# A change to a kernel

A Trainium2 kernel in Tile for eight cores. Each change is traced through the code before it is run; then its result is given, and at the end why.

## The inputs

From the reference program:

~~~python
D_MODEL = 2048
BATCH = 1
SEQ = 256
DEPTH = 1
CTX_LEN = 256
GRID_W = 64
GLA_HEADS = 4
GLA_V_WIDTH = D_MODEL // 2
GLA_K_WIDTH = GLA_V_WIDTH // 2
GLA_HEAD_K = GLA_K_WIDTH // GLA_HEADS
GLA_HEAD_V = GLA_V_WIDTH // GLA_HEADS
GLA_GATE_RANK = 16
GLA_GATE_TEMP = 16.0
GLA_CHUNK = 64
HY_WIDTH = D_MODEL // 2
HY_EMB_DIM = 33
HY_FILTER_HIDDEN = 64
HY_N_INNER = 2
HY_FAST_DECAY = 0.3
HY_SLOW_DECAY = 1.5
HY_DECAY_TARGET = 1e-2
FFN_HIDDEN = ((8 * D_MODEL // 3 + 255) // 256) * 256
NORM_EPS = 1e-6
IN_SIZES = (GLA_K_WIDTH, GLA_K_WIDTH, GLA_V_WIDTH, GLA_GATE_RANK, GLA_GATE_RANK,
            GLA_V_WIDTH, 3 * HY_WIDTH, 2 * D_MODEL)
IN_WIDTH = sum(IN_SIZES)
IN_OFFSETS = tuple(sum(IN_SIZES[:i + 1]) for i in range(len(IN_SIZES) - 1))
CTX_COL_START = IN_SIZES[0]
CTX_COL_END = sum(IN_SIZES[:5])
kernel_name = "hybrid_gla_hyena_dit_layer"
~~~

The reference program's inputs, by name, type and shape, before any split over the cores:

~~~text
x: bfloat16 [1, 256, 2048]
c: bfloat16 [1, 2048]
ctx: bfloat16 [1, 256, 2048]
c_ctx: bfloat16 [2048]
w_ada: bfloat16 [1, 2048, 12288]
b_ada: bfloat16 [1, 12288]
norm_pre_mix: bfloat16 [1, 2048]
norm_post_mix: bfloat16 [1, 2048]
norm_pre_ffn: bfloat16 [1, 2048]
norm_post_ffn: bfloat16 [1, 2048]
w_in: bfloat16 [1, 2048, 10272]
gla_wg_f: bfloat16 [1, 16, 512]
gla_bg_f: bfloat16 [1, 512]
gla_wg_b: bfloat16 [1, 16, 512]
gla_bg_b: bfloat16 [1, 512]
gla_norm: bfloat16 [1, 256]
hy_short_w: bfloat16 [1, 3, 3072]
hy_short_b: bfloat16 [1, 3072]
hy_emb_w: bfloat16 [1, 33, 64]
hy_emb_b: bfloat16 [1, 64]
hy_mlp_w: bfloat16 [1, 2, 64, 64]
hy_mlp_b: bfloat16 [1, 2, 64]
hy_freq: bfloat16 [1, 3, 64]
hy_out_w: bfloat16 [1, 64, 2048]
hy_skip: bfloat16 [1, 1024]
p_gla: bfloat16 [1, 1024, 2048]
p_hy: bfloat16 [1, 1024, 2048]
w_out: bfloat16 [1, 2048, 2048]
ffn_gate: bfloat16 [1, 2048, 5632]
ffn_up: bfloat16 [1, 2048, 5632]
ffn_down: bfloat16 [1, 5632, 2048]
~~~

## The kernel

This version passes the check below. Parts that the changes do not touch are left out, as marked.

~~~python
import math
import ml_dtypes
import numpy as np
from concourse import bass, mybir
AF = mybir.ActivationFunctionType
OP = mybir.AluOpType
BF = mybir.dt.bfloat16
F32 = mybir.dt.float32
EPS = 1e-6
RING = ("core_a", "core_b", "hbm")
def input_shard_spec():
    return {
        "p_gla": (None, None, RING),
        "p_hy": (None, None, RING),
        "w_out": (None, RING, None),
        "ffn_gate": (None, None, RING),
        "ffn_up": (None, None, RING),
        "ffn_down": (None, RING, None),
    }
CB_ID, CB_ONE, CB_C, CB_S, CB_ST = 0, 128, 256, 768, 1280
CB_MF, CB_MB, CB_3F, CB_3B, CB_LF, CB_LB = 1792, 2048, 2304, 2432, 2560, 2688
CB_N = 2816
def const_bf16():
    cb = np.zeros((128, CB_N), np.float32)
# ... lines 25 to 52 left out
def const_f32():
    cf = np.zeros((128, 16), np.float32)
    t = np.linspace(0.0, 1.0, 256, dtype=np.float32).reshape(2, 128).T
    cf[:, 0:2] = -t
    cf[:, 2:4] = 1.0
    cf[0, 2] = 0.0
    sc = np.full((256,), 2.0 / 512, np.float32)
    sc[0] = 1.0 / 512
    cf[:, 4:6] = sc.reshape(2, 128).T
    sc[0] = 0.0
    cf[:, 6:8] = sc.reshape(2, 128).T
    cf[0, 8] = 1.0 / 512
    return cf
def const_z():
    L = 256
    t = np.linspace(0.0, 1.0, L, dtype=np.float32)[:, None]
    w = (2.0 * math.pi / L) * np.arange(L, dtype=np.float32)[:, None]
    fr = np.linspace(1e-4, 15, 16, dtype=np.float32)[None, :]
    z = np.concatenate([t, np.cos(fr * w), -np.sin(fr * w)], axis=-1)
    return np.ascontiguousarray(z.T.astype(np.float32))
def const_delta():
    return np.abs(np.linspace(math.log(0.3) / 1e-2, math.log(1.5) / 1e-2, 1024, dtype=np.float32)).reshape(1, 1024)
def kernel(tc, ins, outs):
    nc = tc.nc
    V, A, G, T, S = nc.vector, nc.scalar, nc.gpsimd, nc.tensor, nc.sync
# ... lines 78 to 88 left out
    ):
        def P(shape, dt=F32, name="pt"):
            return ps.tile(shape, dt, tag="pt", name=name)
        def W():
            return wp.tile([128, 16, 256], BF, tag="w8", name="w8")
        def Q(name):
            return qp.tile([128, 5632], BF, tag="q", name=name)
        def X(name):
            return xp.tile([128, 2048], BF, tag="x", name=name)
        def B1(shape, dt=BF, name="b1"):
            return b1p.tile(shape, dt, tag="b", name=name)
        def T2(shape, dt=F32, name="t2"):
            return t2p.tile(shape, dt, tag="t", name=name)
        queued = []
        def bulk(out, in_, depth=3):
            i = S.dma_start(out=out, in_=in_)
            if len(queued) >= depth:
                tc.add_manual_dep(i.ins, queued[-depth].ins.name,
                                  mybir.DependencyInfo(mybir.DependencyClass.Sync, mybir.DependencyReason.DATA),
                                  reason="few bulk loads in flight")
            queued.append(i)
        def wload(src):
            t = W()
            for k in (0, 8):
                bulk(t[:, k:k + 8, :], src[:, k:k + 8, :])
            return t
        r0 = sb.tile([128, 8, 8], F32, name="r0")
        r0b = sb.tile([128, 8, 8], F32, name="r0b")
        rx = sb.tile([128, 8, 512], BF, name="rx")
        rc = sb.tile([128, 8, 512], BF, name="rc")
        r1 = sb.tile([128, 8, 512], BF, name="r1")
        def halves(t):
            f = t[:].rearrange("p a b -> p (a b)")
            return [f[:, a * 2048:(a + 1) * 2048].rearrange("p (s n) -> p s n", s=8) for a in range(2)]
        r2, r3, r5 = halves(rc), halves(rx), halves(r1)
        r4 = r2
        with tc.collective(replica_groups=groups, sems=14, shared_outs=[r0[:], r0b[:], rx[:], rc[:], r1[:]]) as cc:
            sems = iter(cc.sems)
            def allgather(dst, src):
                k = next(sems)
                n = cc.remote_dma_broadcast_einops(dst, src, remote_sem=k, repeat="R p f -> S p R f")
                cc.wait_inc(k, n, acquire=[dst])
            def alltoall(dst, src):
                k = next(sems)
                n = cc.remote_dma_broadcast_einops(dst, src, remote_sem=k, rearrange="R p S f -> S p R f")
                cc.wait_inc(k, n, acquire=[dst])
            cst = sb.tile([32, 128], BF, name="cst")
            A.dma_start(out=cst[0:16, :], in_=ins["c"][0].rearrange("(r d) -> r d", d=128))
            A.dma_start(out=cst[16:32, :], in_=ins["c_ctx"][:].rearrange("(r d) -> r d", d=128))
            cbt = nc.inline_tensor(const_bf16(), name="cb_tab")
            cb = sb.tile([128, CB_N], BF, name="cb")
# ... lines 140 to 142 left out
            hyw = sb.tile([64, 64 * 3], BF, name="hyw")
            hyr = sb.tile([8, 64], BF, name="hyr")
            cf = sb.tile([128, 16], F32, name="cf")
            zt = sb.tile([33, 256], F32, name="zt")
# ... lines 147 to 161 left out
            def load_ada(j):
                return wload(wa[:, :, bass.ds(spid * 256 + j * 2048, 256)])
            ada = {0: load_ada(0), 1: load_ada(1)}
            rows = lambda ap: ap.rearrange("(r d) -> r d", d=128)
            va = sb.tile([32, 128], BF, name="va")
            vst = sb.tile([128, 128], BF, name="vst")
# ... lines 168 to 170 left out
            wlr = sb.tile([128, 16, 32], BF, name="wlr")
            bulk(wlr[:], wi[:, :, 2048:2080])
            bulk(cb[:, CB_MF:], cbt[:, CB_MF:])
            w0 = W()
            for n, off in ((0, sh * 128 + st * 5152 + st * sh * 128), (1, sh * 128 + 512 + st * 4768 + st * sh * 128)):
                for k in (0, 8):
                    bulk(w0[:, k:k + 8, n * 128:(n + 1) * 128], wi[:, k:k + 8, bass.ds(off, 128)])
            bulk(cb[:, 256:CB_MF], cbt[:, 256:CB_MF])
            w2 = wload(wi[:, :, bass.ds(sh * 256 + 2080 + st * 2048, 256)])
            wm = [wload(wi[:, :, bass.ds(spid * 256 + 6176 + i * 2048, 256)]) for i in range(2)]
            wpj = W()
            bulk(wpj[:, 0:8, :], ins["p_gla"][0].rearrange("(k p) n -> p k n", p=128))
            bulk(wpj[:, 8:16, :], ins["p_hy"][0].rearrange("(k p) n -> p k n", p=128))
            ident = cb[:, CB_ID:CB_ID + 128]
            ones = cb[:, CB_ONE:CB_ONE + 128]
            Ct = cb[:, CB_C:CB_C + 512].rearrange("p (s f) -> p s f", s=2)
            Sp = cb[:, CB_S:CB_S + 512].rearrange("p (s f) -> p s f", s=2)
            St = cb[:, CB_ST:CB_ST + 512].rearrange("p (s f) -> p s f", s=2)
            epst = sb.tile([128, 1], F32, name="epst")
# ... lines 190 to 193 left out
            cT = sb.tile([128, 16, 2], BF, name="cT")
# ... lines 195 to 197 left out
            rs = sb.tile([64, 4], F32, name="rs")
# ... lines 199 to 213 left out
            hywf = sb.tile([64, 192], F32, name="hywf")
# ... lines 215 to 218 left out
            hbf = sb.tile([64, 8], F32, name="hbf")
            V.tensor_copy(hbf[:, 0:6], pb[:, 0:6])
            hprev = zt
            MAGIC = 12582912.0
            def mlp(i, hprev):
# ... lines 224 to 232 left out
                hnext = T2([64, 256]) if i < 2 else sb.tile([64, 256], BF, name="hd2")
# ... lines 234 to 240 left out
            vta = sb.tile([128, 28], F32, name="vta")
            V.tensor_copy(vta[:], pva[:])
            pm = P([128, 8])
            m0 = sb.tile([128, 8], F32, name="m0")
            for j in range(2):
                for h in range(2):
                    c0 = (j * 2 + h) * 2
                    for k in range(16):
                        T.matmul(pm[:, c0:c0 + 2], lhsT=ada[j][:, k, h * 128:(h + 1) * 128], rhs=cT[:, k, :], start=k == 0, stop=k == 15)
            V.tensor_tensor(m0[:].rearrange("p (a c) -> p a c", c=2), pm[:].rearrange("p (a c) -> p a c", c=2),
                            vta[:, 16:20].unsqueeze(2).broadcast_to([128, 4, 2]), OP.add)
            allgather(r0[:], m0[:])
            G.dma_start(out=cf[:], in_=nc.inline_tensor(const_f32(), name="cf_tab")[:, :])
            for i, k in enumerate(["norm_post_mix", "norm_pre_ffn", "norm_post_ffn"]):
                G.dma_start(out=vst[i * 16:(i + 1) * 16, :], in_=rows(ins[k][0]))
            G.dma_start(out=vst[48:50, :], in_=rows(ins["gla_norm"][0]))
# ... lines 257 to 260 left out
            wg = sb.tile([33, 256], BF, name="wg")
# ... lines 262 to 265 left out
            outw = sb.tile([64, 512], BF, name="outw")
            G.dma_start(out=outw[:].rearrange("p (a n) -> p a n", a=2), in_=ins["hy_out_w"][0].rearrange("k (a n) -> k a n", a=2)[:, :, bass.ds(gh * 256, 256)])
            delta = sb.tile([128, 256], F32, name="delta")
# ... lines 269 to 271 left out
            hmask = sb.tile([128, 1], BF, name="hmask")
            G.dma_start(out=hmask[:], in_=nc.inline_tensor(hmt.astype(ml_dtypes.bfloat16), name="hm_tab")[bass.ds(gpid, 1), :].broadcast_to([128, 1]))
            allgather(rc[:], sc[:].rearrange("p k t -> p (k t)"))
            hprev = mlp(1, hprev)
            def warm(n):
                pt = P([128, 512])
                for _ in range(n):
                    T.matmul(pt[:], lhsT=ident, rhs=ada[0][:, 0:2, :].rearrange("p a b -> p (a b)"), start=True, stop=True)
            warm(8)
            pv = P([128, 128], BF)
            T.transpose(pv[:, 0:76], vst[0:76, :], ident[0:76, 0:76])
            vt = sb.tile([128, 76], F32, name="vt")
            V.tensor_copy(vt[:], pv[:, 0:76])
            pxm = P([128, 16, 32], BF)
            for k in range(16):
                T.transpose(pxm[:, k, :], xm[0:32, k * 128:(k + 1) * 128], ident[0:32, 0:32])
            x2 = sb.tile([128, 16, 32], F32, name="x2")
            V.tensor_copy(x2[:], pxm[:])
            r0v = r0[:].rearrange("p s (j k c) -> p j c s k", j=2, k=2)
            amod = sb.tile([128, 2, 16], F32, name="amod")
            smod = sb.tile([128, 2, 16], F32, name="smod")
# ... lines 293 to 300 left out
            def load_ffn(g, a):
                t = Q("wgu")[:].rearrange("p (k n) -> p k n", k=16)
                for k in (0, 8):
                    bulk(t[:, k:k + 8, :], fw[a][:, k:k + 8, g * 352:(g + 1) * 352])
                return t
            wgu = [[load_ffn(0, 0), load_ffn(0, 1)], None]
            def modulate(dst, src, c):
                v = src[:].rearrange("p s (k a t) -> p k a s t", k=16, a=2)
                for k in range(16):
                    o = dst[:, k, :].rearrange("p (a s t) -> p a s t", a=2, s=8)
                    if c == 1 and k % 3 == 1:
                        G.tensor_scalar(o, v[:, k], amod[:, c, k:k + 1], smod[:, c, k:k + 1], OP.mult, OP.add)
                    elif k % 3 == 2:
                        A.activation(o, v[:, k], AF.Identity, scale=amod[:, c, k:k + 1], bias=smod[:, c, k:k + 1])
                    else:
                        V.tensor_scalar(o, v[:, k], amod[:, c, k:k + 1], smod[:, c, k:k + 1], OP.mult, OP.add)
# ... lines 317 to 319 left out
            lr_tok = sb.tile([128, 4, 32], BF, name="lr_tok")
            def lr_z(first, h):
                pz = P([128, 64])
                for t in range(2):
                    for k in range(16):
                        T.matmul(pz[:, t * 32:t * 32 + 32], lhsT=h[:, k, t * 128:(t + 1) * 128], rhs=wlr[:, k, :], start=k == 0, stop=k == 15)
                V.tensor_copy(lr_tok[:, first:first + 2, :], pz[:].rearrange("p (t n) -> p t n", t=2))
            def gates_in(first, lrT):
                pl = P([32, 256], BF)
                for t in range(2):
                    T.transpose(pl[:, t * 128:(t + 1) * 128], lr_tok[:, first + t, :], ident)
                V.tensor_copy(lrT[0:32, :], pl[:])
            def gates_out(la, lrT):
                pg = P([128, 512])
                for t in range(2):
                    T.matmul(pg[:, t * 256:(t + 1) * 256], lhsT=lrT[:, t * 128:(t + 1) * 128], rhs=wg[:], start=True, stop=True)
                ab = T2([128, 512])
                A.activation(ab[:], pg[:], AF.Abs)
                A.activation(ab[:], ab[:], AF.Exp, scale=-1.0)
                A.activation(ab[:], ab[:], AF.Ln, bias=1.0)
                V.scalar_tensor_tensor(la[:].rearrange("p a b -> p (a b)"), pg[:], 0.0, ab[:], OP.min, OP.subtract)
            la_x = B1([128, 2, 256])
            la_c = B1([128, 2, 256])
            lrT_x = sb.tile([33, 256], BF, name="lrT_x")
            lrT_c = sb.tile([33, 256], BF, name="lrT_c")
            G.memset(lrT_x[:], 1.0)
            G.memset(lrT_c[:], 1.0)
            def ztile(w, c0, out):
                for k in range(16):
                    T.matmul(out, lhsT=w[:, k, c0:c0 + 128], rhs=hx[:, k, :], start=k == 0, stop=k == 15)
            def conv(dst, src, part, i):
                w = lambda tap: vt[:, 50 + tap * 6 + part * 2 + i:51 + tap * 6 + part * 2 + i]
                A.activation(dst, src, AF.Identity, scale=w(1), bias=vt[:, 68 + 2 * part + i:69 + 2 * part + i])
                d3 = dst.rearrange("p (r t) -> p r t", t=64)
                s3 = src.rearrange("p (r t) -> p r t", t=64)
                V.scalar_tensor_tensor(d3[:, :, 1:64], s3[:, :, 0:63], w(0), d3[:, :, 1:64], OP.mult, OP.add)
                V.scalar_tensor_tensor(d3[:, :, 0:63], s3[:, :, 1:64], w(2), d3[:, :, 0:63], OP.mult, OP.add)
            def sigmoid(dst, src, shape):
                tmp = T2([128] + shape[1:])[0:shape[0]]
                A.activation(tmp, src, AF.Abs)
                A.activation(tmp, tmp, AF.Exp, scale=-1.0)
                A.activation(tmp, tmp, AF.Ln, bias=1.0)
                V.scalar_tensor_tensor(tmp, src, 0.0, tmp, OP.min, OP.subtract)
                A.activation(dst, tmp, AF.Exp)
            v_tok = sb.tile([128, 2, 256], BF, name="v_tok")
            v_c = B1([128, 2, 256])
            k_c = sb.tile([128, 2, 128], BF, name="k_c")
            def v_z(h, dst, t):
                pz = P([128, 256])
                for k in range(16):
                    T.matmul(pz[:], lhsT=h[:, k, t * 128:(t + 1) * 128], rhs=w1[:, k, :], start=k == 0, stop=k == 15)
                A.copy(dst[:, t, :], pz[:])
            def k_z(t):
                pz = P([128, 128])
                for k in range(16):
                    T.matmul(pz[:], lhsT=hc[:, k, t * 128:(t + 1) * 128], rhs=w0[:, k, 128:256], start=k == 0, stop=k == 15)
                A.copy(k_c[:, t, :], pz[:])
            qs = sb.tile([128, 256], BF, name="qs")
            kb = sb.tile([128, 256], BF, name="kb")
# ... lines 379 to 385 left out
            lr_z(2, hc)
            pz0 = P([128, 2, 256])
            ztile(w0, 0, pz0[:, 0, :])
            gates_in(2, lrT_c)
# ... lines 390 to 393 left out
            for i in range(2):
                conv(cv21[:, 0, i, :], pz0[:, i, :], 2, i)
# ... lines 396 to 400 left out
            eb = [sb.tile([128, 256], BF, name=f"eb{d}") for d in range(2)]
# ... lines 402 to 415 left out
            kst = sb.tile([128, 4, 128], BF, name="kst")
# ... lines 417 to 419 left out
            for d in range(2):
                for lst, a, b, nm in ((qd, qs, eq, "qd"), (kd, kb, ek, "kd"), (qb, qs, eb, "qb")):
                    t = sb.tile([128, 256], BF, name=f"{nm}{d}") if nm == "qb" else B1([128, 256])
                    V.tensor_tensor(t[:], a[:], b[d][:], OP.mult)
                    lst.append(t)
            pz2 = P([128, 2, 256])
            ztile(w2, 0, pz2[:, 0, :])
# ... lines 427 to 439 left out
            sT = sb.tile([128, 4, 128], BF, name="sT")
# ... lines 441 to 449 left out
            for i in range(2):
                conv(cv21[:, 1, i, :], pz2[:, i, :], 1, i)
            u = B1([128, 2, 256])
            G.tensor_tensor(u[:], cv21[:, 0], cv21[:, 1], OP.mult)
            dec = T2([128, 2, 256])
            for i in range(2):
                A.activation(dec[:, i, :], delta[:], AF.Exp, scale=cf[:, i:i + 1])
            hs = B1([128, 2, 256])
            hd = B1([128, 2, 256])
            for i in range(2):
                ph = P([128, 512])
                T.matmul(ph[:], lhsT=hprev[:, i * 128:(i + 1) * 128], rhs=outw[:], start=True, stop=True)
                hfs = T2([128, 256])
                V.tensor_tensor(hfs[:], ph[:, 0:256], dec[:, i, :], OP.mult)
                hbs = T2([128, 256])
                V.scalar_tensor_tensor(hbs[:], ph[:, 256:512], cf[:, 2 + i:3 + i], dec[:, i, :], OP.mult, OP.mult)
                G.tensor_tensor(hs[:, i, :], hbs[:], hfs[:], OP.add)
                G.tensor_tensor(hd[:, i, :], hbs[:], hfs[:], OP.subtract)
            k_z(0)
# ... lines 469 to 474 left out
            k_z(1)
            sg = T2([128, 2, 256])
            sigmoid(sg[:], pz2[:], [128, 2, 256])
            for dv in range(2):
                V.scalar_tensor_tensor(sg[:, dv, :], pz2[:, dv, :], vt[:, 48 + dv:49 + dv], sg[:, dv, :], OP.mult, OP.mult)
# ... lines 480 to 487 left out
            cv0 = X("cv0")[:, 0:1024].bitcast(F32).rearrange("p (i t) -> p i t", i=2)
            px = P([128, 2, 256], BF)
            for i in range(2):
                for t in range(2):
                    T.transpose(px[:, i, t * 128:(t + 1) * 128], v_tok[:, t, i * 128:(i + 1) * 128], ident)
            fa = sb.tile([128, 2, 256], BF, name="fa")
            fb = sb.tile([128, 2, 256], BF, name="fb")
            fc = sb.tile([128, 2, 256], BF, name="fc")
            for f in range(2):
                pf = P([128, 2, 256])
                for i in range(2):
                    T.matmul(pf[:, 0, :], lhsT=Ct[:, i, f * 128:(f + 1) * 128], rhs=hs[:, i, :], start=i == 0, stop=i == 1)
                for i in range(2):
                    T.matmul(pf[:, 1, :], lhsT=Sp[:, i, f * 128:(f + 1) * 128], rhs=hd[:, i, :], start=i == 0, stop=i == 1)
                A.mul(fa[:, f, :], pf[:, 0, :], cf[:, 4 + f:5 + f])
                V.tensor_scalar(fc[:, f, :], pf[:, 0, :], cf[:, 6 + f:7 + f], None, OP.mult)
                A.mul(fb[:, f, :], pf[:, 1, :], cf[:, 6 + f:7 + f])
            pf = P([128, 256])
            for i in range(2):
                T.matmul(pf[:], lhsT=Sp[:, i, 0:128], rhs=hs[:, i, :], start=i == 0, stop=i == 1)
            V.scalar_tensor_tensor(fc[:, 0, :], pf[:], cf[:, 8:9], fc[:, 0, :], OP.mult, OP.add)
            for i in range(2):
                conv(cv0[:, i, :], px[:, i, :], 0, i)
            kw = B1([128, 4, 128])
            for d in range(2):
                V.tensor_tensor(kw[:, 2 * d:2 * d + 2, :], k_c[:], ew[:, 2 * d:2 * d + 2, :], OP.mult)
            v_z(hc, v_c, 0)
            y4 = X("y4")[:].rearrange("p (a f t) -> p a f t", a=4, f=2)
            V.tensor_tensor(y4[:, 0], ur[:], fa[:], OP.mult)
            V.tensor_tensor(y4[:, 1], vi[:], fb[:], OP.mult)
            V.tensor_tensor(y4[:, 0], y4[:, 0], y4[:, 1], OP.add)
            V.tensor_tensor(y4[:, 2], vi[:], fc[:], OP.mult)
            V.tensor_tensor(y4[:, 3], ur[:], fb[:], OP.mult)
            V.tensor_tensor(y4[:, 2], y4[:, 2], y4[:, 3], OP.subtract)
            v_z(hc, v_c, 1)
            py = P([128, 2, 256])
            for i in range(2):
                for n, (src, tab) in enumerate(((0, Ct), (2, St))):
                    for f in range(2):
                        T.matmul(py[:, i, :], lhsT=y4[:, src, f, i * 128:(i + 1) * 128], rhs=tab[:, f, :], start=n == 0 and f == 0, stop=n == 1 and f == 1)
            ps0 = P([128, 2, 256])
            for d in range(2):
                for t in range(2):
                    T.matmul(ps0[:, d, :], lhsT=kw[:, 2 * d + t, :], rhs=v_c[:, t, :], start=t == 0, stop=t == 1)
            state = [[None] * 4, [None] * 4]
            order = [[0, 1, 2, 3], [3, 2, 1, 0]]
            for d in range(2):
                t = sb.tile([128, 256], BF, name=f"st{d}0")
                V.tensor_copy(t[:], ps0[:, d, :])
                state[d][order[d][0]] = t
            for n in range(3):
                for d in range(2):
# ... lines 540 to 544 left out
                    t = sb.tile([128, 256], BF, name=f"st{d}{n + 1}")
                    V.scalar_tensor_tensor(t[:], state[d][c][:], eb[d][:, last:last + 1], pkv[:], OP.mult, OP.add)
                    state[d][nx] = t
            yh = B1([128, 2, 256])
            for i in range(2):
                V.scalar_tensor_tensor(cv21[:, 0, i, :], u[:, i, :], vt[:, 74 + i:75 + i], py[:, i, :], OP.mult, OP.add)
            V.tensor_tensor(yh[:], cv21[:, 0], cv0, OP.mult)
# ... lines 552 to 562 left out
            osq = B1([128, 2, 256])
# ... lines 564 to 571 left out
            s1 = sb.tile([128, 2, 256], BF, name="s1")
# ... lines 573 to 594 left out
            m1 = sb.tile([128, 8], F32, name="m1")
            md = sb.tile([128, 4, 16], F32, name="md")
# ... lines 597 to 599 left out
            def mod2(js):
                pm2 = P([128, 8])
                lo, hi = (js[0] - 2) * 2, (js[-1] - 1) * 2
                for j in js:
                    for h in range(2):
                        c0 = (j - 2) * 2 + h
                        for k in range(16):
                            T.matmul(pm2[:, c0:c0 + 1], lhsT=ada[j][:, k, h * 128:(h + 1) * 128], rhs=cT[:, k, 0:1], start=k == 0, stop=k == 15)
                V.tensor_tensor(m1[:, lo:hi], pm2[:, lo:hi], vta[:, 20 + lo:20 + hi], OP.add)
                allgather(r0b[:, :, lo:hi], m1[:, lo:hi])
            r1v = r1[:].rearrange("p s (a t) -> p s a t", a=2)
            def merge(a):
                tk = slice(a * 128, (a + 1) * 128)
                gate = []
                for i in range(2):
                    pg = P([128, 2, 128])
                    for q in range(2):
                        for k in range(16):
                            T.matmul(pg[:, q, :], lhsT=wm[i][:, k, q * 128:(q + 1) * 128], rhs=hx[:, k, tk], start=k == 0, stop=k == 15)
                    t = sb.tile([128, 2, 128], BF, name=f"gate{a}{i}")
                    sigmoid(t[:], pg[:], [128, 2, 128])
                    gate.append(t)
                return gate
# ... lines 623 to 635 left out
            def reduce_out(rhs, lhs, nk, dst, between=None):
                snd = snp.tile([128, 8, 16, 16], BF, tag="snd", name="snd")
                for c in range(0, 16, 4):
                    pt = P([128, 4, 128])
                    for i in range(4):
                        for k in range(nk):
                            T.matmul(pt[:, i, :], lhsT=lhs(k, c + i), rhs=rhs(k), start=k == 0, stop=k == nk - 1)
                    o = snd[:, :, c:c + 4, :].rearrange("p s c t -> p c s t")
                    i_ = pt[:].rearrange("p c (s t) -> p c s t", s=8)
                    if c == 4 and between:
                        between()
                    if c % 8 == 0:
                        V.tensor_copy(o, i_)
                    else:
                        A.copy(o, i_)
                alltoall(dst, snd[:].rearrange("p s c t -> p s (c t)"))
            def reduce_in(r):
                pt = P([128, 256])
                for s in range(8):
                    T.matmul(pt[:], lhsT=ident, rhs=r[:, s, :], start=s == 0, stop=s == 7)
                return pt[:].rearrange("p (c t) -> p c t", c=16)
            def rstd(src):
                sq = B1([128, 16, 16])
                A.activation(sq[:], src, AF.Square)
                pt = P([128, 16])
                for k in range(16):
                    T.matmul(pt[:], lhsT=ones, rhs=sq[:, k, :], start=k == 0, stop=k == 15)
                r = T2([128, 16])
                A.activation(r[:], pt[:], AF.Ln, scale=1.0 / 2048, bias=epst[:])
                A.activation(r[:], r[:], AF.Exp, scale=-0.5)
                return r[:].unsqueeze(1).broadcast_to([128, 16, 16])
            bc = lambda a: md[:, a, :].unsqueeze(2).broadcast_to([128, 16, 16])
            def mid(a):
                xa = x2[:, :, a * 16:(a + 1) * 16]
                py = reduce_in(r2[a])
                yield
                ra = rstd(py)
                t1 = T2([128, 16, 16])
                V.tensor_tensor(t1[:], py, bc(0), OP.mult)
                V.tensor_tensor(t1[:], t1[:], ra, OP.mult)
                V.tensor_tensor(xa, xa, t1[:], OP.add)
                yield
                rb = rstd(xa)
                t2 = T2([128, 16, 16])
                V.tensor_tensor(t2[:], xa, bc(2), OP.mult)
                V.tensor_tensor(t2[:], t2[:], rb, OP.mult)
                h2 = B1([128, 16, 16])
                V.tensor_tensor(h2[:], t2[:], bc(1), OP.add)
                allgather(r3[a], h2[:].rearrange("p c t -> p (c t)"))
            act = [[sb.tile([128, 3, 128], BF, name=f"act{a}{g}") for g in range(2)] for a in range(2)]
            def gate_up(a, gm):
                g, m = gm // 3, gm % 3
                r3v = r3[a].rearrange("p s (c t) -> p c s t", c=16)
                n = 128 if m < 2 else 96
                pt = P([128, 2, 128])
                for i in range(2):
                    for k in range(16):
                        T.matmul(pt[0:n, i, :], lhsT=wgu[g][i][:, k, m * 128:m * 128 + n], rhs=r3v[:, k], start=k == 0, stop=k == 15)
                sil = T2([128, 128])
                sigmoid(sil[0:n, :], pt[0:n, 0, :], [n, 128])
                V.tensor_tensor(sil[0:n, :], sil[0:n, :], pt[0:n, 0, :], OP.mult)
                V.tensor_tensor(act[a][g][0:n, m, :], sil[0:n, :], pt[0:n, 1, :], OP.mult)
            def down(a):
                reduce_out(lambda k: act[a][k // 3][0:kn[k], k % 3, :], lambda k, c: wd[k // 2][0:kn[k], k % 2, c * 128:(c + 1) * 128], 6, r4[a])
            def last(a):
                xa = x2[:, :, a * 16:(a + 1) * 16]
                py = reduce_in(r4[a])
                ra = rstd(py)
                t1 = T2([128, 16, 16])
                V.tensor_tensor(t1[:], py, bc(3), OP.mult)
                V.tensor_tensor(t1[:], t1[:], ra, OP.mult)
                ob = B1([128, 2, 128])
                V.tensor_tensor(ob[:].rearrange("p g (t c) -> p c g t", c=8), xa.rearrange("p (c g) t -> p c g t", g=2),
                                t1[:].rearrange("p (c g) t -> p c g t", g=2), OP.add)
                po = P([128, 2, 128], BF)
                for g in range(2):
                    T.transpose(po[:, g, :], ob[:, g, :], ident)
                so = B1([128, 2, 128])
                V.tensor_copy(so[:], po[:])
                allgather(r5[a], so[:].rearrange("p g d -> p (g d)"))
            def store(a):
                ov = outs[0][0, a * 128:(a + 1) * 128, :].rearrange("(s t) (c n) -> (t c) s n", s=8, c=8)
                (S, A)[a].dma_start(out=ov, in_=r5[a])
# ... lines 719 to 722 left out
            V.scalar_tensor_tensor(mdv(2), rbv[:, 2], 1.0, vv2(16), OP.add, OP.mult)
            def out_proj(a, m, between=None):
                reduce_out(lambda k: m[:, k, :], lambda k, c: wov[:, k, c * 128:(c + 1) * 128], 2, r2[a], between)
            for mg in project(0, gate_a):
# ... lines 727 to 735 left out
            out_proj(1, mg, lambda: next(m0, None))
# ... lines 737 to 739 left out
            for n in range(12):
                gate_up(n // 6, n % 6)
                if n in (1, 2, 3):
                    next(m1_, None)
            down(0)
            down(1)
            last(0)
            last(1)
# ... lines 748 to 750 left out
~~~

## The check

Each version is built for the chip and then run in the instruction-level simulator with its race detector on. The run must end, and the outputs must be finite and agree with the reference within bounds. A version can fail by a data race, a semaphore race, a deadlock, NaN or inf, wrong values, a read of memory that it has not written, or a refusal by the build. The simulator fills memory that was never written with NaN and refuses most reads of bytes that still belong to an earlier tile. Tile gives a tile its slot at its first write; tiles of one tag take their slots in the order in which the code first writes them, while other ready work may be reordered; a deadlock over slots is found when the kernel is built. The race detector takes semaphore waits and drains, with what follows from them, as order. Queue order serves between TensorE's matmuls and transposes, except in the row-tile case below; on another engine it does not order a compute instruction's write after an earlier compute instruction's read, whatever the distance. It also counts as data races, when nothing orders them, two engines on one PSUM bank and 32-partition quadrant, reads included; two matmuls from different row tiles of one tiling mode into one bank and quadrant; and two Pool instructions in which different Q7 cores both read or both write the same 16 partitions, the cores being counted from each operand's start partition. A wait on an engine's compute instruction covers its earlier compute instructions. Most reads of SBUF or PSUM bytes last written under another tensor's name are refused, padding included.

## Change 1, to the kernel above

~~~diff
--- before.py
+++ after.py
@@ -100,13 +100,16 @@
         def T2(shape, dt=F32, name="t2"):
             return t2p.tile(shape, dt, tag="t", name=name)
         queued = []
-        def bulk(out, in_, depth=3):
+        def bulk(out, in_, depth=3, after=None):
             i = S.dma_start(out=out, in_=in_)
             if len(queued) >= depth:
                 tc.add_manual_dep(i.ins, queued[-depth].ins.name,
                                   mybir.DependencyInfo(mybir.DependencyClass.Sync, mybir.DependencyReason.DATA),
                                   reason="few bulk loads in flight")
             queued.append(i)
+            if after is not None:
+                tc.add_manual_dep(i.ins, after.ins.name, mybir.DependencyInfo(mybir.DependencyClass.Sync, mybir.DependencyReason.DATA),
+                                  reason="an exchange goes first")
         def wload(src):
             t = W()
             for k in (0, 8):
@@ -170,17 +173,6 @@
             w1 = wload(wi[:, :, bass.ds(sh * 256 + 1024 + st * 2080, 256)])
             wlr = sb.tile([128, 16, 32], BF, name="wlr")
             bulk(wlr[:], wi[:, :, 2048:2080])
-            bulk(cb[:, CB_MF:], cbt[:, CB_MF:])
-            w0 = W()
-            for n, off in ((0, sh * 128 + st * 5152 + st * sh * 128), (1, sh * 128 + 512 + st * 4768 + st * sh * 128)):
-                for k in (0, 8):
-                    bulk(w0[:, k:k + 8, n * 128:(n + 1) * 128], wi[:, k:k + 8, bass.ds(off, 128)])
-            bulk(cb[:, 256:CB_MF], cbt[:, 256:CB_MF])
-            w2 = wload(wi[:, :, bass.ds(sh * 256 + 2080 + st * 2048, 256)])
-            wm = [wload(wi[:, :, bass.ds(spid * 256 + 6176 + i * 2048, 256)]) for i in range(2)]
-            wpj = W()
-            bulk(wpj[:, 0:8, :], ins["p_gla"][0].rearrange("(k p) n -> p k n", p=128))
-            bulk(wpj[:, 8:16, :], ins["p_hy"][0].rearrange("(k p) n -> p k n", p=128))
             ident = cb[:, CB_ID:CB_ID + 128]
             ones = cb[:, CB_ONE:CB_ONE + 128]
             Ct = cb[:, CB_C:CB_C + 512].rearrange("p (s f) -> p s f", s=2)
@@ -247,9 +239,20 @@
                     c0 = (j * 2 + h) * 2
                     for k in range(16):
                         T.matmul(pm[:, c0:c0 + 2], lhsT=ada[j][:, k, h * 128:(h + 1) * 128], rhs=cT[:, k, :], start=k == 0, stop=k == 15)
-            V.tensor_tensor(m0[:].rearrange("p (a c) -> p a c", c=2), pm[:].rearrange("p (a c) -> p a c", c=2),
+            sent = V.tensor_tensor(m0[:].rearrange("p (a c) -> p a c", c=2), pm[:].rearrange("p (a c) -> p a c", c=2),
                             vta[:, 16:20].unsqueeze(2).broadcast_to([128, 4, 2]), OP.add)
             allgather(r0[:], m0[:])
+            bulk(cb[:, CB_MF:], cbt[:, CB_MF:], after=sent)
+            w0 = W()
+            for n, off in ((0, sh * 128 + st * 5152 + st * sh * 128), (1, sh * 128 + 512 + st * 4768 + st * sh * 128)):
+                for k in (0, 8):
+                    bulk(w0[:, k:k + 8, n * 128:(n + 1) * 128], wi[:, k:k + 8, bass.ds(off, 128)])
+            bulk(cb[:, 256:CB_MF], cbt[:, 256:CB_MF])
+            w2 = wload(wi[:, :, bass.ds(sh * 256 + 2080 + st * 2048, 256)])
+            wm = [wload(wi[:, :, bass.ds(spid * 256 + 6176 + i * 2048, 256)]) for i in range(2)]
+            wpj = W()
+            bulk(wpj[:, 0:8, :], ins["p_gla"][0].rearrange("(k p) n -> p k n", p=128))
+            bulk(wpj[:, 8:16, :], ins["p_hy"][0].rearrange("(k p) n -> p k n", p=128))
             G.dma_start(out=cf[:], in_=nc.inline_tensor(const_f32(), name="cf_tab")[:, :])
             for i, k in enumerate(["norm_post_mix", "norm_pre_ffn", "norm_post_ffn"]):
                 G.dma_start(out=vst[i * 16:(i + 1) * 16, :], in_=rows(ins[k][0]))
@@ -277,16 +280,7 @@
                 pt = P([128, 512])
                 for _ in range(n):
                     T.matmul(pt[:], lhsT=ident, rhs=ada[0][:, 0:2, :].rearrange("p a b -> p (a b)"), start=True, stop=True)
-            warm(8)
-            pv = P([128, 128], BF)
-            T.transpose(pv[:, 0:76], vst[0:76, :], ident[0:76, 0:76])
-            vt = sb.tile([128, 76], F32, name="vt")
-            V.tensor_copy(vt[:], pv[:, 0:76])
-            pxm = P([128, 16, 32], BF)
-            for k in range(16):
-                T.transpose(pxm[:, k, :], xm[0:32, k * 128:(k + 1) * 128], ident[0:32, 0:32])
-            x2 = sb.tile([128, 16, 32], F32, name="x2")
-            V.tensor_copy(x2[:], pxm[:])
+            warm(6)
             r0v = r0[:].rearrange("p s (j k c) -> p j c s k", j=2, k=2)
             amod = sb.tile([128, 2, 16], F32, name="amod")
             smod = sb.tile([128, 2, 16], F32, name="smod")
@@ -347,13 +341,13 @@
             def ztile(w, c0, out):
                 for k in range(16):
                     T.matmul(out, lhsT=w[:, k, c0:c0 + 128], rhs=hx[:, k, :], start=k == 0, stop=k == 15)
-            def conv(dst, src, part, i):
+            def conv(dst, src, part, i, E=V):
                 w = lambda tap: vt[:, 50 + tap * 6 + part * 2 + i:51 + tap * 6 + part * 2 + i]
                 A.activation(dst, src, AF.Identity, scale=w(1), bias=vt[:, 68 + 2 * part + i:69 + 2 * part + i])
                 d3 = dst.rearrange("p (r t) -> p r t", t=64)
                 s3 = src.rearrange("p (r t) -> p r t", t=64)
-                V.scalar_tensor_tensor(d3[:, :, 1:64], s3[:, :, 0:63], w(0), d3[:, :, 1:64], OP.mult, OP.add)
-                V.scalar_tensor_tensor(d3[:, :, 0:63], s3[:, :, 1:64], w(2), d3[:, :, 0:63], OP.mult, OP.add)
+                E.scalar_tensor_tensor(d3[:, :, 1:64], s3[:, :, 0:63], w(0), d3[:, :, 1:64], OP.mult, OP.add)
+                E.scalar_tensor_tensor(d3[:, :, 0:63], s3[:, :, 1:64], w(2), d3[:, :, 0:63], OP.mult, OP.add)
             def sigmoid(dst, src, shape):
                 tmp = T2([128] + shape[1:])[0:shape[0]]
                 A.activation(tmp, src, AF.Abs)
@@ -383,6 +377,15 @@
             gates_in(0, lrT_x)
             v_z(hx, v_tok, 1)
             gates_out(la_x, lrT_x)
+            pv = P([128, 128], BF)
+            T.transpose(pv[:, 0:76], vst[0:76, :], ident[0:76, 0:76])
+            vt = sb.tile([128, 76], F32, name="vt")
+            V.tensor_copy(vt[:], pv[:, 0:76])
+            pxm = P([128, 16, 32], BF)
+            for k in range(16):
+                T.transpose(pxm[:, k, :], xm[0:32, k * 128:(k + 1) * 128], ident[0:32, 0:32])
+            x2 = sb.tile([128, 16, 32], F32, name="x2")
+            V.tensor_copy(x2[:], pxm[:])
             lr_z(2, hc)
             pz0 = P([128, 2, 256])
             ztile(w0, 0, pz0[:, 0, :])
@@ -391,8 +394,6 @@
             ztile(w0, 128, pz0[:, 1, :])
             A.copy(kb[:], pz0[:, 1, :])
             gates_out(la_c, lrT_c)
-            for i in range(2):
-                conv(cv21[:, 0, i, :], pz0[:, i, :], 2, i)
             pk = P([128, 2, 128], BF)
             for t in range(2):
                 T.transpose(pk[:, t, :], kb[:, t * 128:(t + 1) * 128], ident)
@@ -413,6 +414,10 @@
                 for t in range(2):
                     T.matmul(p3[:, d * 2 + t, :], lhsT=cb[:, (CB_3F, CB_3B)[d]:(CB_3F, CB_3B)[d] + 128], rhs=la_x[:, t, d * 128:(d + 1) * 128], start=True, stop=True)
             A.activation(e3[:], p3[:], AF.Exp, scale=1.0 / 16)
+            for i in range(2):
+                conv(cv21[:, 0, i, :], pz0[:, i, :], 2, i)
+            pz2 = P([128, 2, 256])
+            ztile(w2, 0, pz2[:, 0, :])
             kst = sb.tile([128, 4, 128], BF, name="kst")
             for d in range(2):
                 V.tensor_tensor(kst[:, 2 * d:2 * d + 2, :], pk[:], e3[:, 2 * d:2 * d + 2, :], OP.mult)
@@ -422,8 +427,20 @@
                     t = sb.tile([128, 256], BF, name=f"{nm}{d}") if nm == "qb" else B1([128, 256])
                     V.tensor_tensor(t[:], a[:], b[d][:], OP.mult)
                     lst.append(t)
-            pz2 = P([128, 2, 256])
-            ztile(w2, 0, pz2[:, 0, :])
+            dec = T2([128, 2, 256])
+            for i in range(2):
+                A.activation(dec[:, i, :], delta[:], AF.Exp, scale=cf[:, i:i + 1])
+            hs = B1([128, 2, 256])
+            hd = B1([128, 2, 256])
+            for i in range(2):
+                ph = P([128, 512])
+                T.matmul(ph[:], lhsT=hprev[:, i * 128:(i + 1) * 128], rhs=outw[:], start=True, stop=True)
+                hfs = T2([128, 256])
+                V.tensor_tensor(hfs[:], ph[:, 0:256], dec[:, i, :], OP.mult)
+                hbs = T2([128, 256])
+                V.scalar_tensor_tensor(hbs[:], ph[:, 256:512], cf[:, 2 + i:3 + i], dec[:, i, :], OP.mult, OP.mult)
+                G.tensor_tensor(hs[:, i, :], hbs[:], hfs[:], OP.add)
+                G.tensor_tensor(hd[:, i, :], hbs[:], hfs[:], OP.subtract)
             pw = P([128, 4, 128])
             for d in range(2):
                 tri = cb[:, (CB_LF, CB_LB)[d]:(CB_LF, CB_LB)[d] + 128]
@@ -447,36 +464,36 @@
                 m = cb[:, (CB_MF, CB_MB)[d] + 128:(CB_MF, CB_MB)[d] + 256]
                 for t in range(2):
                     V.copy_predicated(sT[:, 2 * d + t, :], m.bitcast(mybir.dt.uint16), psc[:, 2 * d + t, :])
+            k_z(0)
+            k_z(1)
             for i in range(2):
                 conv(cv21[:, 1, i, :], pz2[:, i, :], 1, i)
             u = B1([128, 2, 256])
-            G.tensor_tensor(u[:], cv21[:, 0], cv21[:, 1], OP.mult)
-            dec = T2([128, 2, 256])
-            for i in range(2):
-                A.activation(dec[:, i, :], delta[:], AF.Exp, scale=cf[:, i:i + 1])
-            hs = B1([128, 2, 256])
-            hd = B1([128, 2, 256])
-            for i in range(2):
-                ph = P([128, 512])
-                T.matmul(ph[:], lhsT=hprev[:, i * 128:(i + 1) * 128], rhs=outw[:], start=True, stop=True)
-                hfs = T2([128, 256])
-                V.tensor_tensor(hfs[:], ph[:, 0:256], dec[:, i, :], OP.mult)
-                hbs = T2([128, 256])
-                V.scalar_tensor_tensor(hbs[:], ph[:, 256:512], cf[:, 2 + i:3 + i], dec[:, i, :], OP.mult, OP.mult)
-                G.tensor_tensor(hs[:, i, :], hbs[:], hfs[:], OP.add)
-                G.tensor_tensor(hd[:, i, :], hbs[:], hfs[:], OP.subtract)
-            k_z(0)
+            V.tensor_tensor(u[:], cv21[:, 0], cv21[:, 1], OP.mult)
+            kw = B1([128, 4, 128])
+            for d in range(2):
+                V.tensor_tensor(kw[:, 2 * d:2 * d + 2, :], k_c[:], ew[:, 2 * d:2 * d + 2, :], OP.mult)
+            v_z(hc, v_c, 0)
             pu = P([128, 2, 256], BF)
             for t in range(2):
                 for i in range(2):
                     T.transpose(pu[:, t, i * 128:(i + 1) * 128], u[:, i, t * 128:(t + 1) * 128], ident)
             uT = B1([128, 2, 256])
             V.tensor_copy(uT[:], pu[:])
-            k_z(1)
-            sg = T2([128, 2, 256])
-            sigmoid(sg[:], pz2[:], [128, 2, 256])
-            for dv in range(2):
-                V.scalar_tensor_tensor(sg[:, dv, :], pz2[:, dv, :], vt[:, 48 + dv:49 + dv], sg[:, dv, :], OP.mult, OP.mult)
+            v_z(hc, v_c, 1)
+            ps0 = P([128, 2, 256])
+            for d in range(2):
+                for t in range(2):
+                    T.matmul(ps0[:, d, :], lhsT=kw[:, 2 * d + t, :], rhs=v_c[:, t, :], start=t == 0, stop=t == 1)
+            cv0 = X("cv0")[:].bitcast(F32).rearrange("p (a i t) -> p a i t", a=2, i=2)
+            px = P([128, 2, 256], BF)
+            for i in range(2):
+                for t in range(2):
+                    T.transpose(px[:, i, t * 128:(t + 1) * 128], v_tok[:, t, i * 128:(i + 1) * 128], ident)
+            A.copy(cv0[:, 1], px[:])
+            for i in range(2):
+                conv(cv0[:, 0, i, :], cv0[:, 1, i, :], 0, i, G)
+            cv0 = cv0[:, 0]
             ur = B1([128, 2, 256])
             vi = B1([128, 2, 256])
             for dst, tab in ((ur, Ct), (vi, Sp)):
@@ -485,50 +502,6 @@
                     for i in range(2):
                         T.matmul(pf[:, f, :], lhsT=tab[:, i, f * 128:(f + 1) * 128], rhs=uT[:, i, :], start=i == 0, stop=i == 1)
                 A.copy(dst[:], pf[:])
-            cv0 = X("cv0")[:, 0:1024].bitcast(F32).rearrange("p (i t) -> p i t", i=2)
-            px = P([128, 2, 256], BF)
-            for i in range(2):
-                for t in range(2):
-                    T.transpose(px[:, i, t * 128:(t + 1) * 128], v_tok[:, t, i * 128:(i + 1) * 128], ident)
-            fa = sb.tile([128, 2, 256], BF, name="fa")
-            fb = sb.tile([128, 2, 256], BF, name="fb")
-            fc = sb.tile([128, 2, 256], BF, name="fc")
-            for f in range(2):
-                pf = P([128, 2, 256])
-                for i in range(2):
-                    T.matmul(pf[:, 0, :], lhsT=Ct[:, i, f * 128:(f + 1) * 128], rhs=hs[:, i, :], start=i == 0, stop=i == 1)
-                for i in range(2):
-                    T.matmul(pf[:, 1, :], lhsT=Sp[:, i, f * 128:(f + 1) * 128], rhs=hd[:, i, :], start=i == 0, stop=i == 1)
-                A.mul(fa[:, f, :], pf[:, 0, :], cf[:, 4 + f:5 + f])
-                V.tensor_scalar(fc[:, f, :], pf[:, 0, :], cf[:, 6 + f:7 + f], None, OP.mult)
-                A.mul(fb[:, f, :], pf[:, 1, :], cf[:, 6 + f:7 + f])
-            pf = P([128, 256])
-            for i in range(2):
-                T.matmul(pf[:], lhsT=Sp[:, i, 0:128], rhs=hs[:, i, :], start=i == 0, stop=i == 1)
-            V.scalar_tensor_tensor(fc[:, 0, :], pf[:], cf[:, 8:9], fc[:, 0, :], OP.mult, OP.add)
-            for i in range(2):
-                conv(cv0[:, i, :], px[:, i, :], 0, i)
-            kw = B1([128, 4, 128])
-            for d in range(2):
-                V.tensor_tensor(kw[:, 2 * d:2 * d + 2, :], k_c[:], ew[:, 2 * d:2 * d + 2, :], OP.mult)
-            v_z(hc, v_c, 0)
-            y4 = X("y4")[:].rearrange("p (a f t) -> p a f t", a=4, f=2)
-            V.tensor_tensor(y4[:, 0], ur[:], fa[:], OP.mult)
-            V.tensor_tensor(y4[:, 1], vi[:], fb[:], OP.mult)
-            V.tensor_tensor(y4[:, 0], y4[:, 0], y4[:, 1], OP.add)
-            V.tensor_tensor(y4[:, 2], vi[:], fc[:], OP.mult)
-            V.tensor_tensor(y4[:, 3], ur[:], fb[:], OP.mult)
-            V.tensor_tensor(y4[:, 2], y4[:, 2], y4[:, 3], OP.subtract)
-            v_z(hc, v_c, 1)
-            py = P([128, 2, 256])
-            for i in range(2):
-                for n, (src, tab) in enumerate(((0, Ct), (2, St))):
-                    for f in range(2):
-                        T.matmul(py[:, i, :], lhsT=y4[:, src, f, i * 128:(i + 1) * 128], rhs=tab[:, f, :], start=n == 0 and f == 0, stop=n == 1 and f == 1)
-            ps0 = P([128, 2, 256])
-            for d in range(2):
-                for t in range(2):
-                    T.matmul(ps0[:, d, :], lhsT=kw[:, 2 * d + t, :], rhs=v_c[:, t, :], start=t == 0, stop=t == 1)
             state = [[None] * 4, [None] * 4]
             order = [[0, 1, 2, 3], [3, 2, 1, 0]]
             for d in range(2):
@@ -545,10 +518,27 @@
                     t = sb.tile([128, 256], BF, name=f"st{d}{n + 1}")
                     V.scalar_tensor_tensor(t[:], state[d][c][:], eb[d][:, last:last + 1], pkv[:], OP.mult, OP.add)
                     state[d][nx] = t
-            yh = B1([128, 2, 256])
-            for i in range(2):
-                V.scalar_tensor_tensor(cv21[:, 0, i, :], u[:, i, :], vt[:, 74 + i:75 + i], py[:, i, :], OP.mult, OP.add)
-            V.tensor_tensor(yh[:], cv21[:, 0], cv0, OP.mult)
+            sg = T2([128, 2, 256])
+            sigmoid(sg[:], pz2[:], [128, 2, 256])
+            for dv in range(2):
+                V.scalar_tensor_tensor(sg[:, dv, :], pz2[:, dv, :], vt[:, 48 + dv:49 + dv], sg[:, dv, :], OP.mult, OP.mult)
+            fa = sb.tile([128, 2, 256], BF, name="fa")
+            fb = sb.tile([128, 2, 256], BF, name="fb")
+            fc = sb.tile([128, 256], BF, name="fc")
+            for f in range(2):
+                pf = P([128, 2, 256])
+                for i in range(2):
+                    T.matmul(pf[:, 0, :], lhsT=Ct[:, i, f * 128:(f + 1) * 128], rhs=hs[:, i, :], start=i == 0, stop=i == 1)
+                for i in range(2):
+                    T.matmul(pf[:, 1, :], lhsT=Sp[:, i, f * 128:(f + 1) * 128], rhs=hd[:, i, :], start=i == 0, stop=i == 1)
+                A.mul(fa[:, f, :], pf[:, 0, :], cf[:, 4 + f:5 + f])
+                A.mul(fb[:, f, :], pf[:, 1, :], cf[:, 6 + f:7 + f])
+                if f == 0:
+                    A.mul(fc[:], pf[:, 0, :], cf[:, 6:7])
+            pf = P([128, 256])
+            for i in range(2):
+                T.matmul(pf[:], lhsT=Sp[:, i, 0:128], rhs=hs[:, i, :], start=i == 0, stop=i == 1)
+            V.scalar_tensor_tensor(fc[:], pf[:], cf[:, 8:9], fc[:], OP.mult, OP.add)
             po = P([128, 2, 256])
             for dv in range(2):
                 for t in range(2):
@@ -560,6 +550,19 @@
                         for d in range(2):
                             T.matmul(po[:, dv, c * 64:(c + 1) * 64], lhsT=state[d][c][:, dv * 128:(dv + 1) * 128], rhs=qb[d][:, c * 64:(c + 1) * 64],
                                      start=False, stop=(c == 2 * t + 1 and d == 1))
+            y4 = X("y4")[:].rearrange("p (a f t) -> p a f t", a=4, f=2)
+            V.tensor_tensor(y4[:, 0], ur[:], fa[:], OP.mult)
+            V.tensor_tensor(y4[:, 1], vi[:], fb[:], OP.mult)
+            V.tensor_tensor(y4[:, 0], y4[:, 0], y4[:, 1], OP.add)
+            V.tensor_tensor(y4[:, 2, 0], vi[:, 0], fc[:], OP.mult)
+            V.tensor_tensor(y4[:, 2, 1], vi[:, 1], fa[:, 1], OP.mult)
+            V.tensor_tensor(y4[:, 3], ur[:], fb[:], OP.mult)
+            V.tensor_tensor(y4[:, 2], y4[:, 2], y4[:, 3], OP.subtract)
+            py = P([128, 2, 256])
+            for i in range(2):
+                for n, (src, tab) in enumerate(((0, Ct), (2, St))):
+                    for f in range(2):
+                        T.matmul(py[:, i, :], lhsT=y4[:, src, f, i * 128:(i + 1) * 128], rhs=tab[:, f, :], start=n == 0 and f == 0, stop=n == 1 and f == 1)
             osq = B1([128, 2, 256])
             A.activation(osq[:], po[:], AF.Square)
             V.tensor_tensor(sg[:], sg[:], po[:], OP.mult)
@@ -569,6 +572,10 @@
             rn = B1([128, 256], F32)
             A.activation(rn[:], pn[:], AF.Ln, scale=1.0 / 256, bias=epst[:])
             A.activation(rn[:], rn[:], AF.Exp, scale=-0.5)
+            yh = B1([128, 2, 256])
+            for i in range(2):
+                V.scalar_tensor_tensor(cv21[:, 0, i, :], u[:, i, :], vt[:, 74 + i:75 + i], py[:, i, :], OP.mult, OP.add)
+            V.tensor_tensor(yh[:], cv21[:, 0], cv0, OP.mult)
             s1 = sb.tile([128, 2, 256], BF, name="s1")
             V.tensor_tensor(s1[:], sg[:], rn[:].unsqueeze(1).broadcast_to([128, 2, 256]), OP.mult)
             V.copy_predicated(s1[:].rearrange("p a b -> p (a b)"), hmask[:].bitcast(mybir.dt.uint16).broadcast_to([128, 512]), yh[:].rearrange("p a b -> p (a b)"))
@@ -642,7 +649,7 @@
                             T.matmul(pt[:, i, :], lhsT=lhs(k, c + i), rhs=rhs(k), start=k == 0, stop=k == nk - 1)
                     o = snd[:, :, c:c + 4, :].rearrange("p s c t -> p c s t")
                     i_ = pt[:].rearrange("p c (s t) -> p c s t", s=8)
-                    if c == 4 and between:
+                    if between:
                         between()
                     if c % 8 == 0:
                         V.tensor_copy(o, i_)
@@ -654,9 +661,11 @@
                 for s in range(8):
                     T.matmul(pt[:], lhsT=ident, rhs=r[:, s, :], start=s == 0, stop=s == 7)
                 return pt[:].rearrange("p (c t) -> p c t", c=16)
-            def rstd(src):
+            def square(src):
                 sq = B1([128, 16, 16])
                 A.activation(sq[:], src, AF.Square)
+                return sq
+            def rstd(sq):
                 pt = P([128, 16])
                 for k in range(16):
                     T.matmul(pt[:], lhsT=ones, rhs=sq[:, k, :], start=k == 0, stop=k == 15)
@@ -668,14 +677,16 @@
             def mid(a):
                 xa = x2[:, :, a * 16:(a + 1) * 16]
                 py = reduce_in(r2[a])
+                sq = square(py)
                 yield
-                ra = rstd(py)
+                ra = rstd(sq)
                 t1 = T2([128, 16, 16])
                 V.tensor_tensor(t1[:], py, bc(0), OP.mult)
                 V.tensor_tensor(t1[:], t1[:], ra, OP.mult)
                 V.tensor_tensor(xa, xa, t1[:], OP.add)
+                sq = square(xa)
                 yield
-                rb = rstd(xa)
+                rb = rstd(sq)
                 t2 = T2([128, 16, 16])
                 V.tensor_tensor(t2[:], xa, bc(2), OP.mult)
                 V.tensor_tensor(t2[:], t2[:], rb, OP.mult)
@@ -691,22 +702,27 @@
                 for i in range(2):
                     for k in range(16):
                         T.matmul(pt[0:n, i, :], lhsT=wgu[g][i][:, k, m * 128:m * 128 + n], rhs=r3v[:, k], start=k == 0, stop=k == 15)
+                return pt, n, a, g, m
+            def gate_up_post(pt, n, a, g, m):
                 sil = T2([128, 128])
                 sigmoid(sil[0:n, :], pt[0:n, 0, :], [n, 128])
                 V.tensor_tensor(sil[0:n, :], sil[0:n, :], pt[0:n, 0, :], OP.mult)
                 V.tensor_tensor(act[a][g][0:n, m, :], sil[0:n, :], pt[0:n, 1, :], OP.mult)
-            def down(a):
-                reduce_out(lambda k: act[a][k // 3][0:kn[k], k % 3, :], lambda k, c: wd[k // 2][0:kn[k], k % 2, c * 128:(c + 1) * 128], 6, r4[a])
+            def down(a, between=None):
+                reduce_out(lambda k: act[a][k // 3][0:kn[k], k % 3, :], lambda k, c: wd[k // 2][0:kn[k], k % 2, c * 128:(c + 1) * 128], 6, r4[a], between)
             def last(a):
                 xa = x2[:, :, a * 16:(a + 1) * 16]
                 py = reduce_in(r4[a])
-                ra = rstd(py)
+                sq = square(py)
+                yield
+                ra = rstd(sq)
                 t1 = T2([128, 16, 16])
                 V.tensor_tensor(t1[:], py, bc(3), OP.mult)
                 V.tensor_tensor(t1[:], t1[:], ra, OP.mult)
                 ob = B1([128, 2, 128])
                 V.tensor_tensor(ob[:].rearrange("p g (t c) -> p c g t", c=8), xa.rearrange("p (c g) t -> p c g t", g=2),
                                 t1[:].rearrange("p (c g) t -> p c g t", g=2), OP.add)
+                yield
                 po = P([128, 2, 128], BF)
                 for g in range(2):
                     T.transpose(po[:, g, :], ob[:, g, :], ident)
@@ -733,17 +749,22 @@
             next(pr)
             next(m0)
             mg = next(pr)
-            out_proj(1, mg, lambda: next(m0, None))
+            next(m0, None)
+            out_proj(1, mg)
             mod2((5,))
             V.tensor_tensor(mdv(3), rbv[:, 3], vv2(32), OP.mult)
             m1_ = mid(1)
             for n in range(12):
-                gate_up(n // 6, n % 6)
+                st_ = gate_up(n // 6, n % 6)
                 if n in (1, 2, 3):
                     next(m1_, None)
+                gate_up_post(*st_)
             down(0)
-            down(1)
-            last(0)
-            last(1)
+            l0, l1 = last(0), last(1)
+            down(1, lambda: next(l0, None))
+            for _ in l0:
+                pass
+            for _ in l1:
+                pass
             store(0)
             store(1)
~~~

### Trace

1. Hunks in order.
- `bulk` gains `after`, a Sync dependency on another instruction.
- The loads of the `cb` tables, `w0`, `w2`, `wm` and `wpj` move behind `allgather(r0[:], m0[:])`; the first carries `after=sent`.
- `warm(8)` becomes `warm(6)`; `pv`/`vt` and `pxm`/`x2` move behind `gates_out(la_x, lrT_x)`.
- `conv` gains an engine `E`; the part-2 conv moves behind `e3`.
- `ztile(w2, 0, ...)` moves ahead of `kst`, and `dec`/`hs`/`hd` move ahead of `pw`. The `k_z` calls, `kw`, `v_z(hc, v_c, ...)`, `ps0` and `cv0` move up. `u` goes to VectorE, and `cv0` takes a whole X tile with its taps on GpSimd.
- `sg` and `fa`/`fb`/`fc` move behind the states, and `fc` shrinks to [128, 256]. `y4`/`py` go behind `po`, `yh` behind `rn`.
- `reduce_out` calls `between` every trip; `rstd` splits into `square` and `rstd`; `gate_up` splits; `last` becomes a generator interleaved with `down(1)`.

2. Moved bulk loads. Can `after=sent` make a cycle? `sent` needs `pm`, hence `ada[0]`, `ada[1]`, `cT` and `vta`. The ada loads are traced before it, and no moved load feeds `pm`. The depth rule points to `queued[-3]`, always an earlier load. Tag `w8` is still written ada0, ada1, w1, w0, w2, wm0, wm1, wpj among the visible tiles. `ident` and `ones` are columns 0 to 255 of `cb`, outside the moved ranges `CB_MF:` and `256:CB_MF`. First visible readers of the moved columns (`CB_3F`, `Ct`) come far later. No cycle follows.

3. Is `vt` read before its new place? Its visible readers are `conv` (columns 50 to 73), `sg` (48, 49) and `yh` (74, 75), all later. `x2` is first read in `mid`. `amod` sits in left-out lines; `vta` exists there, but its exact source is unseen. `xm` is held longer, and whether an X-tag tile is first written in that gap is also unseen.

4. `conv` on GpSimd. Could an operand be in PSUM? The Trainium skill says GpSimd cannot touch PSUM. `A.copy(cv0[:, 1], px[:])` evacuates first, and the call is `conv(cv0[:, 0, i, :], cv0[:, 1, i, :], 0, i, G)`: source, destination and `vt` scalars are all SBUF. The sizes fit: 2048 bf16 are 1024 fp32, equal to 2·2·256. In tap 0, input `d3[:, :, 1:64]` and the output coincide element for element, while `s3` is the other half of the tile. Tap 2 reads what tap 0 wrote; partitions start at 0 in both, so each core meets its own 16, and Tile tracks the dependency. Whether the builder takes `scalar_tensor_tensor` on Pool is not stated by the Trainium skill; nothing printed refuses it. That remains a risk.

5. The new name: `cv0 = cv0[:, 0]` is rebound only after both conv calls, so `yh` multiplies the filtered half [128, 2, 256]. ScalarE fills each `cv0[:, 0, i, :]` in whole before its taps.

6. Does `fc` lose block 1? Formerly `fc[:, 1]` was `pf` times `cf[:, 7]`. In `const_f32`, columns 4:6 and 6:8 differ only through `sc[0]`, which is row 0 of columns 4 and 6; columns 5 and 7 are both 2/512. So `vi[:, 1]` times `fa[:, 1]` gives the same product. Block 0 is written by `A.mul(fc[:], pf[:, 0, :], cf[:, 6:7])` at f = 0, before the `cf[:, 8:9]` correction. `y4[:, 2, 0]` and `y4[:, 2, 1]` are both written before the subtraction. The numbers agree.

7. `hs`/`hd` earlier: is `hprev` final there? `mlp` at i = 2 yields `hd2` in bf16, but its call is left out. The lines around the insertion show only `pz2`, then `pw` and `tri`. A call between `pw` and the old `dec` cannot be excluded from the print, though nothing suggests it. `cf`, `delta` and `outw` are loaded well before.

8. B1 slots. Visible live tiles at `hd`: `la_c`, two `qd`, two `kd`, `hs`, `hd`, so seven. The old peak among visible tiles is six (`u`, `hs`, `hd`, `uT`, `ur`, `vi`), with `eq`/`ek` unseen. If only six slots exist, is `hd` waiting a deadlock? Its slot comes back when `qd`/`kd` or `la_c` are last read by the `pw` and score matmuls. Those are TensorE work and need neither `hd` nor any later B1 tile visible here, so they can go ahead. Afterwards `hs`, `hd`, `u`, `kw`, `v_c`, `uT` make six; `kw` and `v_c` end at `ps0`, then `ur` and `vi` make six again. `bufs` is not printed.

9. T2: `dec`, `hfs`, `hbs` now precede `ew`'s region, and `sg` starts only after `dec` has ended. If `hd` waits as in step 8, `dec` and `hfs`/`hbs` pairs may be held, but the score matmuls visibly need no T2 tile. PSUM: across the long stretch only `pz2` is held, with a few short-lived tiles; `pz0` ends at the moved conv. Groups inside one bank still run one after another on disjoint columns.

10. Generators. `mid` has two yields and needs three calls. For `m0`, one lambda call (at c = 4) becomes one explicit `next(m0, None)`, so the count is unchanged. `m1_` gets three, at n = 1, 2, 3, before n = 6 reads `r3[1]`. `gate_up_post(*st_)` receives five values in the returned order.

11. `down(1)`: c = 0 runs reduce and square of `last(0)`; c = 4 runs up to `ob`; c = 8 transposes and sends `r5[0]`; c = 12 gets None. `for _ in l0` is then empty, and `l1` runs after `alltoall(r4[1])`. The exchange order becomes `r5[0]`, `r4[1]`, `r5[1]` on every core; the number of `next(sems)` is unchanged. Sending `r5[0]` needs `r4[0]` and earlier exchanges, all issued before it, so no wait circle.

12. Remote overwrite: `r5[0]` is s = 0..3 of `r1`, holding both token halves. May another core still read `r1` for `project(1)`? The transposes follow the c = 0 matmuls of `down(1)` on TensorE, which complete in program order. Those need `act[1]`, hence `r3[1]` from all cores, hence `r2[1]` from all cores, hence every core's `out_proj(1)` after its `project(1)`. The chain also holds for `r4[1]` over `r2[1]`, through the received `r3[1]`. The body of `project` is left out.

13. `square` and post-processing: `sq` is kept over a yield, `py` remains a live PSUM tile, and `square(xa)` comes after the update of `xa`. Tile orders the ScalarE and VectorE reads of one bank.

14. Weighing: no visible fault. The riskiest new access is the early `r5[0]` broadcast over `r1`, closed by `down(1)`'s first matmuls needing `act[1]`. What remains is unseen: the place of `mlp(2)`, the slot counts, and the Pool form of `scalar_tensor_tensor`. The forecast is that the version passes.

Verdict before the run: it passes the check (chance of passing: 75 in 100).

### Result

The version was refused by the build.

~~~text
ValueError: I-847: Engine Pool is invalid for TensorScalarPtr instruction. Must be DVE. A scalar_tensor_tensor runs only on the Vector engine (DVE), and the compiler refuses the program. Use nc.vector.scalar_tensor_tensor
~~~

## Trying a fix

I-847 says that a TensorScalarPtr instruction sits on engine Pool although it must be on DVE, and ties it to scalar_tensor_tensor. Step 4 left this open as a risk. The change lets `conv` issue both taps through `E`, and `conv(cv0[:, 0, i, :], cv0[:, 1, i, :], 0, i, G)` passes GpSimd. With two taps and two values of `i`, four such instructions reach Pool. The SBUF operands do not help, because the operation itself is refused. A repair has to put these taps on VectorE. The default `E=V` does so once the argument `G` is dropped from the call; the other `conv` calls already use it. A product and an add kept on GpSimd would need a further tile. The other printed GpSimd arithmetic is `tensor_scalar` and `tensor_tensor`, as in the passing kernel.

~~~diff
--- before.py
+++ after.py
@@ -493,5 +493,5 @@
             A.copy(cv0[:, 1], px[:])
             for i in range(2):
-                conv(cv0[:, 0, i, :], cv0[:, 1, i, :], 0, i, G)
+                conv(cv0[:, 0, i, :], cv0[:, 1, i, :], 0, i)
             cv0 = cv0[:, 0]
             ur = B1([128, 2, 256])
~~~

All printed `scalar_tensor_tensor` calls then run on VectorE, so I-847 goes. Shapes, values and tile counts stay as changed, and the taps read and write SBUF halves from partition 0. The refusal may have hidden a second fault: the slot counts of tags `b`, `t` and `pt`, the unseen call of `mlp` for i = 2, or a left-out caller of `between`, now called on every trip. None is visible, so a pass is more likely than not. Chance of passing: 77 in 100.

The patched version passed the check.

The run confirms that with the four taps of `cv0` on VectorE the build accepts the program and the check passes; the patched version was not run on a chip. The patch cures the fault. It gives up one part of the change, the taps of `cv0` on GpSimd. The try put it too strictly that a repair has to put these taps on VectorE: the message binds only the fused instruction, and a product and an add as separate `tensor_scalar` and `tensor_tensor` instructions do not fall under it. The parameter `E` stays without a caller that passes it, and the evacuation by `A.copy(cv0[:, 1], px[:])` stays too, although VectorE may read PSUM.

## Why change 1 failed

The rule that decides comes from the message: a `scalar_tensor_tensor` runs only on the Vector engine, wherever its operands lie. Before the change `conv` had no engine argument and named `V` in both tap lines, so none of its calls could put the instruction on Pool.

On a chip. The build refuses this version, so no program exists and nothing reaches a chip.

The trace in hindsight. Step 4 stopped short. It quoted the deciding call and saw the question, but answered only that "nothing printed refuses it" and left the matter as a risk; the absence of a printed rule does not show that the engine accepts the instruction. The false conclusions are in step 14: "no visible fault" and the forecast that the version passes. Step 14 also named the Pool form only among unseen matters and called the `r5[0]` broadcast the riskiest access, although the engine choice stood in plain lines.

The printed kernel gave a warning short of proof. Every `scalar_tensor_tensor` in it is on `V`, while the printed Pool compute is limited to `tensor_scalar`, `tensor_tensor` and `memset`. The fused form on `G` was thus a new pairing of instruction and engine with no example behind it. The PSUM check in step 4 was right but answered a different question. The patched version passed with the other hunks in place, so none of the unseen matters in step 14 hid a second fault that the check reports.

To carry over. When a change gives an instruction to another engine, check that the engine accepts that instruction, apart from whether it can reach the operands; the build message here allows a `scalar_tensor_tensor` on the Vector engine only.
